# A change to a kernel

A Trainium2 kernel in raw Bass. Each change is traced through the code before it is run; then its result is given, and at the end why.

## The inputs

From the reference program:

~~~python
D_MODEL = 2048
BATCH = 1
SEQ = 256
DEPTH = 1
ATTN_WIDTH = D_MODEL // 2
HEAD_DIM_ATTN = 128
N_HEADS_ATTN = ATTN_WIDTH // HEAD_DIM_ATTN
DILATION_PATTERNS = ((128, 1), (512, 4), (2048, 16))
RET_WIDTH = D_MODEL // 2
N_HEADS_RET = 4
RET_V_DIM = RET_WIDTH // N_HEADS_RET
RET_QK_DIM = RET_V_DIM // 2
RET_CHUNK = 128
MIX_WIDTH = ATTN_WIDTH + RET_WIDTH
IN_SPLIT_SIZES = (ATTN_WIDTH, ATTN_WIDTH, ATTN_WIDTH, ATTN_WIDTH,
                  N_HEADS_RET * RET_QK_DIM, N_HEADS_RET * RET_QK_DIM, RET_WIDTH, RET_WIDTH)
IN_PROJ_WIDTH = sum(IN_SPLIT_SIZES)
IN_SPLIT_IDX = tuple(int(i) for i in np.cumsum(IN_SPLIT_SIZES)[:-1])
NORM_EPS = 1e-6
MASK_VALUE = -1e30
DEPTH_2 = 2
N_A = DEPTH_2 // 2
N_B = DEPTH_2 - N_A
A_QK_DIM = 128
A_V_DIM = 2 * A_QK_DIM
A_HEADS = D_MODEL // A_V_DIM
A_WIDTH = A_HEADS * A_V_DIM
B_HEAD_DIM = 128
B_HEADS = D_MODEL // B_HEAD_DIM
B_WIDTH = B_HEADS * B_HEAD_DIM
BLOCK = 128
NEG = -1e30
EPS = 1e-5
_drawn_inputs = setup_inputs
def setup_inputs(seed=0):
    out = dict(first_inputs(seed))
    for name, value in second_inputs(seed + 1).items():
        if name != "x":
            out[name + "_2"] = value
    return out
def setup_inputs(seed=0):
    import zlib
    import numpy as np
    out = dict(_drawn_inputs(seed))
    spreads = {}
    factors = {'norm_gain': 8.0,
     'b_ada': 3.62,
     'final_gain': 2.694,
     'b_mod_2': 5.839,
     'a_lam_k2_2': 8.0,
     'a_subln_g_2': 8.0,
     'kv_b_mod_2': 8.0}
    for name, (base, spread) in spreads.items():
        noise = np.random.default_rng([zlib.crc32(name.encode()), seed]).standard_normal(out[name].shape)
        drawn = base * np.exp(spread * noise) if base else spread * noise
        out[name] = __import__('jax').numpy.asarray(drawn.astype(out[name].dtype))
    for name, factor in factors.items():
        out[name] = (out[name] * factor).astype(out[name].dtype)
    return out
~~~

## The kernel

This version passes the check below. Parts that the changes do not touch are left out, as marked.

~~~python
import math
from contextlib import ExitStack
import numpy as np
import concourse.bass as bass
from concourse import mybir
F32 = mybir.dt.float32
F32R = mybir.dt.float32r
ALU = mybir.AluOpType
ACT = mybir.ActivationFunctionType
P = 128
D = 2048
SEQ = 256
TT = SEQ // P
KT = D // P
# ... lines 15 to 19 left out
GEMV_RING = 3
# ... lines 21 to 27 left out
WIDE = 256
QK_SCALE = HEAD ** -0.5
DILATIONS = ((128, 1), (512, 4), (2048, 16))
NEG = -1e30
FLT_MAX = 3e38
NORM_EPS = 1e-6
EPS = 1e-5
LAM_INIT = 0.8 - 0.6 * math.exp(-0.3 * 0)
DN_ALPHA = (2.0 * 2) ** 0.25
(ADA_SHIFT, ADA_SCALE, ADA_GATE, A_SHIFT, A_SCALE, A_GATE, KV_SHIFT, KV_SCALE, B_SHIFT, B_SCALE,
 B_GATE) = range(11)
MODS = 11
PAIRS = 29
PAIR_TILES = {3: 8, 4: 8, 5: 10, 6: 11, 7: 8, 8: 3, 9: 4, 10: 8, 11: 8, 12: 8, 13: 8, 14: 4, 15: 4, 16: 6, 17: 7,
              18: 3, 19: 5, 20: 4, 21: 8, 22: 3, 23: 5, 24: 4, 25: 4, 26: 3}
PAIR_STEPS = 2 * STEPS
STEP_HALVES = (2, 5, 8, 11, 14, 17, 20, 23, 25, 27, 29, 31, 33, 35, 37)
STEP_AT = [{h: s for s, h in enumerate(STEP_HALVES)}] + 2 * [{2 * s: s for s in range(1, 19)}]
ATTENTION_PAIR = (4, 14, 24)
GATE_PAIR = (5, 15, 25)
OUT_PAIR = (7, 17, 27)
NORM_PAIR = (8, 18)
COVER = 6
EARLY_IN_PAIR = 2
TILE_ROUNDS = ((0, 0), (0, 1), (0, 2), (1, 0), (1, 1), (1, 2), (0, 3), (1, 3))
BY_ACT = (1, 2, 4, 5, 7)
BY_HALVES = (0, 3, 6)
TURN_PAIR = (0, 7, 9, 17, 19, 23, 27)
FORGET_PAIR = 21
FORGET_COPY, FORGET_TURN, FORGET_SIGMOID = 4, 6, 11
FORGET_SUMS = 2
TURN_BEGINS = {6: 1, 16: 3, 22: 5, 26: 6}
TURN_ENDS = {7: 1, 17: 3, 27: 6}
GATED_ROUNDS = 6
# ... lines 62 to 69 stand in the diff
HEAD_TILES = 2 * KT
PARTED = {0: 8, 1: 8, 2: 2, 4: 2, 3: 2, 5: 2, 8: 4, 6: 8, 9: 6, 7: 8}
PART_BANKS = ({0: 0, 1: 1, 2: 2, 4: 3, 3: 2, 5: 3, 8: 2, 6: 3, 9: 2, 7: 2},
              {2: 0, 4: 1, 3: 3, 5: 2, 0: 0, 1: 1, 8: 0, 9: 1, 6: 0, 7: 1})
FRONT = [((0, 0), (1, 0)), ((2, 0), (4, 0)), ((2, 1), (4, 1)), ((0, 1), (1, 1)), ((3, 0), (3, 1)), ((5, 0), (5, 1)),
         ((8, 0), (8, 1)), ((6, 0), (6, 1))]
FRONT += [((p, kt), (q, kt)) for kt in (2, 3) for p, q in ((8, 6), (0, 1))]
FRONT += [((9, kt), (9, kt + 1)) for kt in (0, 2)]
FRONT += [((p, kt), (q, kt)) for kt in (4, 5) for p, q in ((9, 6), (0, 1))]
FRONT += [((7, kt), (7, kt + 1)) for kt in (0, 2, 4)]
FRONT += [((p, kt), (q, kt)) for kt in (6, 7) for p, q in ((0, 1), (6, 7))]
FRONT += [((q, kt), (q, kt + 1)) for q in (2, 4, 3, 5) for kt in (2, 4, 6)]
FRONT += [((p, kt), (q, kt)) for kt in range(8, KT - 2) for p, q in ((2, 4), (3, 5))]
# ... lines 83 to 94 stand in the diff
               ("a_w_in_2", 4096, 4, BY_TOKEN), ("a_w_in_2", 2048, 4, BY_UNIT), ("a_w_in_2", 0, 4, BY_UNIT),
               ("a_w_in_2", 6144, 4, BY_TOKEN), ("a_w_out_2", 0, 4, BY_TOKEN),
               ("kv_w_2", 2048, 2, BY_TOKEN), ("kv_w_2", 0, 4, BY_UNIT), ("kv_w_2", 3072, 2, BY_TOKEN),
               ("b_w_in_2", 0, 4, BY_UNIT), ("b_w_in_2", 2048, 4, BY_TOKEN), ("b_w_out_2", 0, 4, BY_TOKEN))
WEIGHT_CHUNKS = sum(n for _, _, n, _ in WEIGHT_RUNS)
UNIT_PAIRS = (11, 12, 13, 14, 20, 21, 23, 24)
UNITS_OF_PAIR = 8
UNIT_KT = KT // 2
FIRST_Q_UNIT = {1: 16, 2: 48}
VALUES_BY = {1: 11, 2: 23}
VEC_GAIN, VEC_BIAS = 0, KT
VEC_FINAL = VEC_BIAS + MODS * KT
VEC_LN_G, VEC_LN_B = VEC_FINAL + KT, VEC_FINAL + 2 * KT
VECS = VEC_FINAL + 3 * KT
GATES = (ADA_GATE, A_GATE, B_GATE)
def gemv_steps(pair):
    n = PAIR_TILES.get(pair, 0)
    first = HEAD_TILES + sum(k for p, k in PAIR_TILES.items() if p < pair)
    if pair == 4:
        return [(h, first + i) for i, h in enumerate((0, 1, 3, 4, 6, 9, 10, 12))]
    begin, end = {3: (0, 16), 5: (0, 15), 8: (1, 9), 18: (1, 9), 22: (0, 7), 9: (6, 16), 19: (5, 16)}.get(pair, (1, 14))
    return [(begin + i * ((end - begin) / n), first + i) for i in range(n)]
def evac_at(pair):
    return 4 * (pair - sum(p < pair for p in UNIT_PAIRS))
def units_before(pair):
    return UNITS_OF_PAIR * sum(p < pair for p in UNIT_PAIRS)
def unit_of(pair, h):
    g, i = divmod(h, 4)
    return units_before(pair) + 2 * g + i % 2, i // 2
def unit_place(unit):
    keys = unit // 16 % 2 == 0
    return int(keys), unit % 16, 1.0 if keys else QK_SCALE
def rounds_at(pair, h):
# ... lines 128 to 176 left out
def t_uses(units, has_probs):
    uses = []
    for pair in range(PAIRS):
        for h in range(PAIR_STEPS):
            for layer in range(3):
                at = h + PAIR_STEPS * (pair - ATTENTION_PAIR[layer])
                if at in STEP_AT[layer]:
                    s = STEP_AT[layer][at]
# ... lines 185 to 198 left out
def two_blocks(nc, a, out):
# ... lines 200 to 222 left out
    with ExitStack() as ctx:
# ... lines 224 to 227 left out
        def sem(name):
            return ctx.enter_context(nc.semaphore(name))
        resid = sb("resid", [P, TT, D])
        act_parts = sb("act_parts", [P, KT, 2, SEQ], F32R)
        act_hi, act_lo = act_parts[:, :, 0], act_parts[:, :, 1]
        with nc.sbuf_tensor("late_hi", [P, COVER - LEAD, STEP_KT, CHUNK], F32R) as late_hi, \
                nc.sbuf_tensor("rest_of_q_and_k", [P, (2 * TT - 1) * D], F32), \
                nc.sbuf_tensor("early_hi", [P, LEAD, STEP_KT, CHUNK], F32R) as early_hi:
            pass
        area = sb("area", [P, 3, TT, D])
# ... lines 238 to 242 left out
        w_lo = sb("w_lo", [P, SLOTS, STEP_KT, CHUNK], F32R)
        gw = sb("gw", [P, GEMV_RING, D])
        c_act = sb("c_act", [P, D])
        vecs = sb("vecs", [P, VECS])
        products = sb("products", [P, MODS, KT])
        mod = sb("mod", [P, MODS, KT])
        scales = sb("scales", [P, 4, KT])
        kv_shift = sb("kv_shift", [P, KT])
        qk_t = sb("qk_t", [P, 2, 4 * P])
        probs = sb("probs", [P, 4 * 384])
        probs_t = sb("probs_t", [P, 2, 4 * P])
        bias = sb("bias", [P, 2, TT * SEQ])
        neg_max = sb("neg_max", [P, 4, TT])
        den = sb("den", [P, 4, TT])
        rden = sb("rden", [P, 4, TT])
        stats = sb("stats", [P, TT, 4, 6])
        moments = sb("moments", [P, TT, 2])
        mean_sq = sb("mean_sq", [P, TT])
        square_sums = sb("square_sums", [P, TT])
        squares = sb("squares", [P, WIDE])
        chunk_squares = sb("chunk_squares", [P, TT, 4])
        most_squares = sb("most_squares", [P, TT])
        rstd = sb("rstd", [P, TT])
        minus_half = sb("minus_half", [P, TT])
        forget = sb("forget", [P, TT * FOX_HEADS])
        wf_hi = sb("wf_hi", [P, KT, FOX_HEADS], F32R)
        wf_lo = sb("wf_lo", [P, KT, FOX_HEADS], F32R)
        w_forget = probs[:, 512:512 + KT * FOX_HEADS].rearrange("p (k n) -> p k n", n=FOX_HEADS)
        ident = sb("ident", [P, P])
        neg_upto = sb("neg_upto", [P, SEQ])
        subln = sb("subln", [P, WIDE])
        b_forget = sb("b_forget", [P, FOX_HEADS])
        decay = sb("decay", [P, 2 * RET_HEADS])
# ... lines 276 to 287 stand in the diff
        bias_first = sem("bias_first")
        x_begun = [sem(f"x_begun{tt}") for tt in range(TT)]
        x_landed = [sem(f"x_landed{tt}") for tt in range(TT)]
        raw_landed = [sem(f"raw_landed{i}") for i in range(SLOTS)]
        gw_landed = [sem(f"gw_landed{i}") for i in range(GEMV_RING)]
        rows_landed = sem("rows_landed")
        bias_landed = [sem(f"bias_landed{i}") for i in range(2)]
        stored = sem("stored")
        hi_ready = sem("hi_ready")
        lo_ready = sem("lo_ready")
        half_used = sem("half_used")
        parted = sem("parted")
        evacuated = sem("evacuated")
        gated = sem("gated")
        gate_stored = sem("gate_stored")
        gate_landed = sem("gate_landed")
        mod_ready = sem("mod_ready")
        tile_done = sem("tile_done")
        head_turned = sem("head_turned")
        head_kept = sem("head_kept")
        head_mod = sem("head_mod")
        head_scaled = sem("head_scaled")
        head_shifted = sem("head_shifted")
        head_hi = sem("head_hi")
        head_lo = sem("head_lo")
        summed = sem("summed")
        measured = sem("measured")
        gemv_used = sem("gemv_used")
        t_ready = sem("t_ready")
        t_free = sem("t_free")
        turned = sem("turned")
        turned_hi = sem("turned_hi")
        turned_lo = sem("turned_lo")
        shifted = sem("shifted")
        scored = sem("scored")
        maxed = sem("maxed")
        exped = sem("exped")
        mixed = sem("mixed")
        weighed = sem("weighed")
        finished = sem("finished")
        unit_low_kept = sem("unit_low_kept")
        unit_kept = sem("unit_kept")
        dve_chain = sem("dve_chain")
        consts_ready = sem("consts_ready")
# ... lines 332 to 337 stand in the diff
        scales_ready = sem("scales_ready")
        sigmoid_to_act = sem("sigmoid_to_act")
        sigmoid_to_dve = sem("sigmoid_to_dve")
        lam_products = sem("lam_products")
        lam_exped = sem("lam_exped")
        decay_ready = sem("decay_ready")
        decay_exped = sem("decay_exped")
        decay_used = sem("decay_used")
        forget_ready = sem("forget_ready")
        forget_stored = sem("forget_stored")
        row_landed = [sem(f"row_landed{i}") for i in range(2)]
        row_masked = sem("row_masked")
        normed = sem("normed")
        resid_ready = sem("resid_ready")
        var_ready = sem("var_ready")
        root_ready = sem("root_ready")
        squared = sem("squared")
        x_squared = sem("x_squared")
        x_meaned = sem("x_meaned")
        meaned = sem("meaned")
        def spare(n):
            return probs[:, n % 3 * CHUNK:(n % 3 + 1) * CHUNK]
        chunk_squared = sem("chunk_squared")
        tile_shifted = sem("tile_shifted")
        first_hi = sem("first_hi")
        first_lo = sem("first_lo")
        tile_shifted_act = sem("tile_shifted_act")
        def wait(eng, s, value):
            if isinstance(value, int) and value <= 0:
                return
            eng.wait_ge(s, value)
        def forget_bias(u):
            return bias[:].rearrange("p a n -> p (a n)")[:, u % 2 * 384:(u % 2 + 1) * 384]
        diagonal = bias[:, 1, CHUNK - P:CHUNK]
        x_half = [slice(n * D // 2, (n + 1) * D // 2) for n in range(2)]
# ... lines 373 to 399 left out
        def row_of(v):
            return v.rearrange("(a n) -> a n", a=1).broadcast_to([P, v.shape[0]])
        def row_slot(g):
            return g % GEMV_RING
        def gemv_slot(g):
            i = row_slot(g)
            return gw[:, i].rearrange("p (t n) -> p t n", t=TT), gw_landed[i], 16 * (g // GEMV_RING + 1)
        def mod_at(g):
            return (g % 2, g // 2) if g < HEAD_TILES else (g // KT, g % KT)
        ret_qk = area[:, Q, :, 1024:2048].rearrange("p t (h c e) -> p t c h e", c=2, e=HEAD)
        def part(q, tt):
            if q in (6, 7):
                return area[:, K, tt, 1024 + (q - 6) * CHUNK:1024 + (q - 5) * CHUNK]
            which, col = (V, 1024 + (q - 8) * CHUNK) if q >= 8 else (q // 2, q % 2 * CHUNK)
            return area[:, which, tt, col:col + CHUNK]
        def part_scale(q):
            return QK_SCALE if q in (0, 1, 7) else 1.0
        def turn_bank(m, r):
            return banks[4 + r % TURN_BANKS]
        def row_places(layer):
            return area[:, K, 1], area[:, Q, 1]
        def y_place(layer):
            return V if layer else Q
        unit_low = qk_t[:].rearrange("p a (b n) -> p (a b) n", n=SEQ)
        def unit_bank(unit):
            return acc_banks[unit % 4]
        def root_at(layer, s):
            u = s - 3
            return u if 0 <= u < UNITS[layer] and is_normed(layer, u) else None
        def steps_of(pair, half):
            for layer in range(3):
                at = half + PAIR_STEPS * (pair - ATTENTION_PAIR[layer])
                if at in STEP_AT[layer]:
                    return layer, STEP_AT[layer][at]
            return None
        w_steps = a["t_steps"]
        MOD_SRC = ([(a["t_ada"], D * i) for i in range(3)] + [(a["t_mod0"], D * i) for i in range(3)]
# ... lines 437 to 442 stand in the diff
        def _(sp):
            sp.dma_start(c_row, a["c"]).then_inc(c_landed[0], 16)
            for n, landed in enumerate((x_begun[1], x_landed[1])):
                sp.dma_start(resid[:, 1, x_half[n]], a["x"][0, P:2 * P, x_half[n]]).then_inc(landed, 16)
            sp.dma_start(vecs[:], a["t_vecs"]).then_inc(vecs_landed, 16)
            def decay_load(n):
                dst, src = ((decay[:, 0:4], row_of(a["ret_decay_logit_f"][0])),
                            (decay[:, 4:8], row_of(a["ret_decay_logit_b"][0])),
                            (side[:, 0], a["t_fwd"]), (side[:, 1], a["t_bwd"]))[n]
                sp.dma_start(dst, src).then_inc(decays_landed, 16)
            def load_step(row, j):
                sp.dma_start(raw[:, j % SLOTS].rearrange("p k n -> p (k n)"), w_steps[bass.ds(row, P), :]
                             ).then_inc(raw_landed[j % SLOTS], 16)
            for k in range(FRONT_STEPS):
                if k == 0:
# ... lines 458 to 463 stand in the diff
                load_step(k * P, k)
                if k == DECAY_LOADS_AT:
                    sp.wait_ge(head_lo, KT)
                if 0 <= k - DECAY_LOADS_AT < DECAY_LOADS:
                    decay_load(k - DECAY_LOADS_AT)
                if 0 <= k - BIAS_LOADS_AT < 2:
                    i = k - BIAS_LOADS_AT
                    sp.dma_start(bias[:, i], a["t_dil"][i]).then_inc(bias_first, 16)
            with sp.Fori(0, WEIGHT_CHUNKS) as i:
                for j in range(STEPS):
                    k = FRONT_STEPS + j
                    sp.wait_ge(half_used, i * STEPS + (k - SLOTS + 1))
                    load_step(i * (STEPS * P) + k * P, j)
            for n in range(2 * TT):
                tt, cols = n // 2, slice(n % 2 * D // 2, (n % 2 + 1) * D // 2)
                sp.wait_ge(resid_ready, 2 * TT + n + 1)
                sp.dma_start(out[0, tt * P:(tt + 1) * P, cols], resid[:, tt, cols]).then_inc(stored, 16)
            sp.wait_ge(stored, 16 * 2 * TT)
        @block.gpsimd
        def _(pool):
            pool.memset(minus_half[:], -0.5).then_inc(consts_ready, 1)
            def load(g):
                dst, landed, _ = gemv_slot(g)
                if g >= GEMV_RING:
# ... lines 488 to 494 stand in the diff
                               ).then_inc(landed, 16)
                if b - 1 in GATES and k == GEMV_RING - 1:
                    store_gate(GATES.index(b - 1))
            def store_gate(layer):
                pool.wait_ge(mod_ready, GATES[layer] - 1)
                pool.dma_start(gate_rows[layer].rearrange("(p k) -> p k", p=P), mod[:, GATES[layer]]
                               ).then_inc(gate_stored, 16)
            def inverse_root(key):
                if key[0] == "head":
                    _, layer, u = key
                    n = HEAD_ROOTS[key]
                    pool.wait_ge(squared, TT * (n + 1))
                    nc.gpsimd.tensor_scalar(mean_sq[:], square_sums[:], 1.0 / WIDE, EPS if layer == 1 else NORM_EPS,
                                            ALU.mult, ALU.add).then_inc(meaned, 1)
                    pool.wait_ge(meaned, n + 1)
                elif key[0] == "x":
                    pool.wait_ge(consts_ready, 1)
                    pool.wait_ge(x_squared, 2 * TT)
                    nc.gpsimd.tensor_tensor(mean_sq[:], most_squares[:], square_sums[:], ALU.add
                                            ).then_inc(x_meaned, 1)
                    pool.wait_ge(x_meaned, 1)
                    nc.gpsimd.tensor_scalar(mean_sq[:], mean_sq[:], 1.0 / D, NORM_EPS,
                                            ALU.mult, ALU.add).then_inc(x_meaned, 1)
                    pool.wait_ge(x_meaned, 2)
                else:
                    _, layer, tt = key
                    pool.wait_ge(var_ready, TT * layer + tt + 1)
                    nc.gpsimd.tensor_tensor(rstd[:, tt:tt + 1], mean_sq[:, tt:tt + 1], minus_half[:, tt:tt + 1],
                                            ALU.pow).then_inc(root_ready, 1)
                    return
                nc.gpsimd.tensor_tensor(rstd[:], mean_sq[:], minus_half[:], ALU.pow).then_inc(root_ready, 1)
            def mask_row(u):
# ... lines 527 to 532 left out
            def loads_after(pair):
                steps = gemv_steps(pair)
                for h in range(PAIR_STEPS):
# ... lines 536 to 539 left out
                    for i, (at, g) in enumerate(steps):
                        if h <= at < h + 1 and g + GEMV_RING < MODS * KT:
# ... lines 542 to 556 left out
            pool.wait_ge(gw_landed[1], 16)
            for g in range(2, HEAD_TILES + GEMV_RING):
                if g == 4:
                    pool.wait_ge(gw_landed[0], 32)
# ... lines 561 to 571 left out
        def _(pe):
            def head():
                pe.wait_ge(ones_ready, 1)
                pe.wait_ge(c_landed[0], 16)
# ... lines 576 to 581 left out
                for r in range(TURNS):
                    if r == 4:
                        pe.wait_ge(xhat_ready[0], 2)
                        pe.wait_ge(silu_ready, 1)
# ... lines 586 to 835 left out
            def values_step(layer, s):
                units, u0, o0 = UNITS[layer], UNIT0[layer], OUT0[layer]
                if has_probs(layer, s - 2):
# ... lines 839 to 845 left out
                    for tt, (c0, c1) in enumerate(blocks(layer)):
                        for j in range((c1 - c0) // P):
                            at = j * SEQ + tt * P if layer == 0 else (tt if j == 0 else 2) * P
                            last = nc.tensor.transpose(t_bank[:, at:at + P], src[:, c0 + j * P:c0 + (j + 1) * P],
                                                       ident[:])
                    last.then_inc(t_ready, 1)
                if 0 <= s - 3 < units and out_of(layer, s - 3) is not None:
# ... lines 853 to 866 left out
                    for tt in range(TT):
                        keys = TT if layer == 0 else tt + 1
                        for j in range(keys):
                            at = j * SEQ + tt * P if layer == 0 else (tt if j == 0 else 2) * P
                            last = nc.tensor.matmul(o_bank[:, tt * w:(tt + 1) * w], pt[:, at:at + P],
# ... lines 872 to 898 left out
                for h in range(PAIR_STEPS):
                    half(FORGET_PAIR, h)
                    if h == FORGET_TURN:
                        forget_turn()
            head()
            for n in range(PAIR_STEPS * ATTENTION_PAIR[0]):
                front_step(n)
            attention_pair(4)
            attention_pair(5)
            attention_pair(6)
            begun_pair(7)
            tiled_pair(8)
            normed_pair(2, 0)
            for p in range(10, 14):
                plain_pair(p)
            attention_pair(14)
            attention_pair(15)
            attention_pair(16)
            begun_pair(17)
            tiled_pair(18)
            normed_pair(4, 1)
            plain_pair(20)
            forget_pair()
            plain_pair(22)
            begun_pair(23)
            attention_pair(24)
            attention_pair(25)
            attention_pair(26)
            begun_pair(27)
            last_pair(PAIRS - 1)
        @block.scalar
        def _(act):
# ... lines 931 to 936 stand in the diff
                wait(act, half_used, half + (1 - LEAD))
                nc.scalar.copy(w_hi[:, b], raw[:, j % SLOTS]).then_inc(hi_ready, 1)
            def chunk_halves(i, scale, chunk, js):
                for j in js:
                    split_high(i * (STEPS * scale) + (STEPS * chunk + j), j,
                               i * (16 * scale) + 16 * (chunk + 1))
            def decay_powers(n):
                act.wait_ge(decay_ready, 1)
                act.wait_ge(decays_landed, 16 * DECAY_LOADS)
                act.wait_ge(evacuated, evac_at(5))
                wait(act, decay_used, n)
                nc.scalar.activation(decay_table(n), side[:, 0], ACT.Exp, scale=decay[:, n:n + 1])
                nc.scalar.activation(decay_other(n), side[:, 1], ACT.Exp,
                                     scale=decay[:, 4 + n:5 + n]).then_inc(decay_exped, 1)
            def keep(dst_of, scale):
                def copy_out(i, p0, c):
                    for tt in range(TT):
                        nc.scalar.activation(dst_of(i, p0, c, tt), acc_banks[2 * c + tt][:], ACT.Copy,
                                             scale=scale).then_inc(evacuated, 1)
                return copy_out
            def silu_gate(layer):
                def copy_out(i, p0, c):
                    if p0 == GATE_PAIR[0]:
                        act.wait_ge(decay_used, RET_HEADS)
                    for tt in range(TT):
                        wait(act, gated, i * 4 + (8 * layer + 4 * (p0 - GATE_PAIR[layer]) + 2 * c + tt - 1))
                        nc.scalar.activation(side[:, tt], acc_banks[2 * c + tt][:], ACT.Silu).then_inc(evacuated, 1)
                return copy_out
            def split_early(p, h):
                act.wait_ge(raw_landed[h], 16 * (2 * p + 1))
                nc.scalar.copy(early_hi[:, h], raw[:, h]).then_inc(hi_ready, 1)
            def split_late(p, n):
# ... lines 969 to 1030 left out
            def pair(i, p0, copy_out):
                for h in range(PAIR_STEPS):
# ... lines 1033 to 1055 left out
                    if (p0, h) == LAMBDA_AT:
# ... lines 1057 to 1100 left out
            def gate_rows_of(layer):
                act.wait_ge(weighed, OUT0[layer] + OUTS[layer])
                act.wait_ge(gate_stored, 16 * (layer + 1))
                act.dma_start(area[:, K, 0], row_of(gate_rows[layer])).then_inc(gate_landed, 16)
            def norm_rows(layer):
                gain, shift = row_places(layer)
                act.wait_ge(weighed, OUT0[layer] + OUTS[layer])
                act.dma_start(gain, row_of(a["final_gain"] if layer == 0 else a["ln_g_2"][layer - 1])
                              ).then_inc(rows_landed, 16)
                if layer:
                    act.dma_start(shift, row_of(a["ln_b_2"][layer - 1])).then_inc(rows_landed, 16)
# ... lines 1112 to 1139 left out
            def values_step(layer, s):
# ... lines 1141 to 1145 left out
                    wait(act, weighed, o0 + h - 1 if h >= 2 else o0)
                    nc.scalar.copy(probs_t[:, h % 2, 0:w], t_bank[:, 0:w]).then_inc(t_free, 1)
                u = s - 3
                if 0 <= u < UNITS[layer] and is_normed(layer, u):
                    act.wait_ge(weighed, OUT0[layer] + out_of(layer, u) + 1)
                    for tt in range(TT):
                        wait(act, squared, TT * HEAD_ROOTS["head", layer, u] + tt)
                        nc.scalar.activation(squares[:],
                                             o_bank[:, tt * WIDE:(tt + 1) * WIDE], ACT.Square,
                                             accum_out=square_sums[:, tt:tt + 1]).then_inc(squared, 1)
            def first_bias(layer):
                act.wait_ge(maxed, 2 * (UNIT0[layer - 1] + UNITS[layer - 1]))
                if layer == 1:
                    for i in range(2):
                        act.dma_start(bias[:, i, 0:384], a["t_diff"][i]).then_inc(bias_landed[i], 16)
                else:
                    act.dma_start(diagonal, a["t_causal"][:, 0:P]).then_inc(bias_landed[0], 16)
            def load_row(u):
                act.wait_ge(forget_stored, 32)
                act.dma_start(forget_bias(u), row_of(forget_sums[u])).then_inc(row_landed[u % 2], 16)
            def sigmoid_exp(n, cols):
                act.wait_ge(sigmoid_to_act, 2 * n + 1)
                nc.scalar.activation(ls[:, 2, 0:cols], ls[:, 1, 0:cols], ACT.Exp).then_inc(sigmoid_to_dve, 1)
            def sigmoid_ln(n, cols):
                act.wait_ge(sigmoid_to_act, 2 * n + 2)
                nc.scalar.activation(ls[:, 4, 0:cols], ls[:, 3, 0:cols], ACT.Ln).then_inc(sigmoid_to_dve, 1)
            def lambda_loads():
                act.wait_ge(turned_lo, TURNS * 2)
                for n, name in enumerate(("a_lam_q1_2", "a_lam_q2_2", "a_lam_k1_2", "a_lam_k2_2")):
                    act.dma_start(probs[:, n * HEAD:(n + 1) * HEAD], row_of(a[name][0])).then_inc(lambda_landed, 16)
                act.dma_start(subln[:], row_of(a["a_subln_g_2"][0])).then_inc(lambda_landed, 16)
            def forget_loads():
                act.wait_ge(weighed, OUT0[1] + OUTS[1])
# ... lines 1179 to 1187 stand in the diff
                    return nc.scalar.activation(c_act[:, n * CHUNK:(n + 1) * CHUNK], banks[4 + n][:], ACT.Silu)
                def square_half(n):
                    nc.scalar.activation(area[:, Q, 0, x_half[n]], resid[:, 0, x_half[n]], ACT.Square,
                                         accum_out=half_sums[n][:, 0:1]).then_inc(x_squared, 1)
                spread_silu(0)
                act.wait_ge(x_begun[0], 16)
                square_half(0)
                spread_silu(1)
                spread_silu(2)
# ... lines 1197 to 1202 stand in the diff
                                         ).then_inc(xhat_ready[0], 1)
            def head_kt(kt):
                act.wait_ge(head_scaled, kt + 1)
                act.wait_ge(head_kept, kt // 2 + 1)
                src = area[:, Q, :, kt * P:(kt + 1) * P]
                scale, shift = scales[:, 0, kt:kt + 1], mod[:, ADA_SHIFT, kt:kt + 1]
                nc.scalar.activation(act_hi[:, kt].rearrange("p (t n) -> p t n", t=TT), src, ACT.Identity,
                                     scale=scale, bias=shift).then_inc(head_hi, 1)
                wait(act, head_lo, kt - 1)
                nc.scalar.activation(side[:, kt % 2, 0:SEQ].rearrange("p (t n) -> p t n", t=TT), src, ACT.Identity,
                                     scale=scale, bias=shift).then_inc(head_shifted, 1)
            def head_step(n):
                split_high(n, n, 16 * (n // SLOTS + 1))
            act.wait_ge(consts_ready, 1)
            nc.scalar.activation(lam[:, 7:8], minus_half[:, 0:1], ACT.Silu)
            head_x()
            def head_keep(r):
                act.wait_ge(head_turned, r + 1)
                nc.scalar.copy(area[:, Q, :, 2 * r * P:2 * (r + 1) * P],
                               banks[r][:].rearrange("p (t n) -> p t n", t=TT)).then_inc(head_kept, 1)
            for r in range(2):
                head_keep(r)
            head_step(0)
            head_keep(2)
            head_kt(0)
            head_step(1)
            for r in range(3, TURNS):
                head_keep(r)
            def keep_part(n):
                for q in closed_at(n, 0):
                    act.wait_ge(half_used, n + 1)
                    for tt in range(TT):
                        nc.scalar.activation(part(q, tt), banks[2 * bank_of(q, 0) + tt][:], ACT.Copy,
                                             scale=part_scale(q)).then_inc(parted, 1)
            def front():
                for m in range(2, FRONT_STEPS + LEAD):
                    n = m - LEAD
                    at = divmod(n, PAIR_STEPS)
                    step = steps_of(*at)
                    if n >= 0:
                        keep_part(n)
                    if step:
                        scores_step(*step)
                    head_step(m)
# ... lines 1247 to 1254 stand in the diff
                        if SHIFT_AT[kt] == m:
                            head_kt(kt)
            def keep_at(which, first, scale=1.0, col=0):
                return keep(lambda i, p0, c, tt: area[:, which, tt, bass.ds(
                    i * (2 * CHUNK) + (col + (2 * (p0 - first) + c) * CHUNK), CHUNK)], scale)
            front()
            pair(0, 5, silu_gate(0))
            pair(0, 6, silu_gate(0))
            norm_rows(0)
            gate_rows_of(0)
            first_bias(1)
            pair(0, 7, None)
            pair(0, 8, None)
            turn_tiles(2, 1, mod[:, A_SHIFT])
            pair(0, 9, keep_at(V, 9))
            pair(0, 10, keep_at(V, 9))
            pair(0, 11, None)
            pair(0, 12, None)
            lambda_loads()
            pair(0, 13, None)
            pair(0, 14, None)
            pair(0, 15, silu_gate(1))
            pair(0, 16, silu_gate(1))
            first_bias(2)
            gate_rows_of(1)
            norm_rows(1)
            forget_loads()
            pair(0, 17, None)
            pair(0, 18, None)
            turn_tiles(4, 2, kv_shift[:])
            pair(0, 19, keep_at(V, 19))
            pair(0, 20, None)
# ... lines 1287 to 1290 left out
            pair(0, 23, None)
            pair(0, 24, None)
            pair(0, 25, silu_gate(2))
            pair(0, 26, silu_gate(2))
            norm_rows(2)
            gate_rows_of(2)
            pair(0, 27, None)
            last_pair(PAIRS - 1)
        @block.vector
        def _(dve):
            chain = [0]
            def link(ins):
                chain[0] += 1
                ins.then_inc(dve_chain, 1)
                dve.wait_ge(dve_chain, chain[0])
            def chunk_halves(i, scale, chunk, js):
                for j in js:
                    dve.wait_ge(hi_ready, i * (STEPS * scale) + (STEPS * chunk + j + 1))
                    nc.vector.tensor_tensor(w_lo[:, j % SLOTS], raw[:, j % SLOTS],
                                            w_hi[:, j % LEAD].bitcast(F32), ALU.subtract).then_inc(lo_ready, 1)
            def split_early(p, h):
                dve.wait_ge(hi_ready, PAIR_STEPS * p + h + 1)
                nc.vector.tensor_tensor(w_lo[:, h], raw[:, h], early_hi[:, h].bitcast(F32), ALU.subtract
                                        ).then_inc(lo_ready, 1)
            def split_late(p, n):
                dve.wait_ge(hi_ready, PAIR_STEPS * p + STEPS + COVER + n + 1)
                nc.vector.tensor_tensor(w_lo[:, COVER + n], raw[:, COVER + n], late_hi[:, n].bitcast(F32), ALU.subtract
                                        ).then_inc(lo_ready, 1)
            def split_low(n):
                j = n % STEPS
                dve.wait_ge(hi_ready, n + 1)
                nc.vector.tensor_tensor(w_lo[:, j % SLOTS], raw[:, j % SLOTS], w_hi[:, j % LEAD].bitcast(F32),
                                        ALU.subtract).then_inc(lo_ready, 1)
# ... lines 1324 to 1330 stand in the diff
                                               op1=ALU.add, accum_out=products[:, b, k:k + 1]
                                               ).then_inc(gemv_used, 1)
            def head_finish(kt):
                dve.wait_ge(gemv_used, 2 * kt + 2)
                nc.vector.tensor_tensor(
                    mod[:, ADA_SHIFT:ADA_SCALE + 1, kt:kt + 1], products[:, ADA_SHIFT:ADA_SCALE + 1, kt:kt + 1],
                    vecs[:, VEC_BIAS:VEC_BIAS + 2 * KT].rearrange("p (b k) -> p b k", b=2)[:, :, kt:kt + 1],
                    ALU.add).then_inc(head_mod, 1)
                dve.wait_ge(head_mod, kt + 1)
                nc.vector.scalar_tensor_tensor(
                    out=scales[:, 0, kt:kt + 1], in0=mod[:, ADA_SCALE, kt:kt + 1], scalar=1.0,
                    in1=vecs[:, VEC_GAIN + kt:VEC_GAIN + kt + 1], op0=ALU.add, op1=ALU.mult).then_inc(head_scaled, 1)
            def head_low(kt):
                dve.wait_ge(head_hi, kt + 1)
                dve.wait_ge(head_shifted, kt + 1)
                nc.vector.tensor_tensor(act_lo[:, kt], side[:, kt % 2, 0:SEQ], act_hi[:, kt].bitcast(F32),
                                        ALU.subtract).then_inc(head_lo, 1)
            def head():
                nc.vector.memset(ones, 1.0).then_inc(ones_ready, 1)
                for n, landed in enumerate((x_begun[1], x_landed[1])):
                    dve.wait_ge(landed, 16)
                    x = resid[:, 1, x_half[n]]
                    nc.vector.tensor_tensor_reduce(out=area[:, Q, 1, x_half[n]], in0=x, in1=x, scale=1.0, scalar=0.0,
                                                   op0=ALU.mult, op1=ALU.add, accum_out=half_sums[n][:, 1:2]
                                                   ).then_inc(x_squared, 1)
                dve.wait_ge(root_ready, 1)
                nc.vector.tensor_scalar(area[:, Q, 1], resid[:, 1], rstd[:, 1:2], None, ALU.mult
                                        ).then_inc(xhat_ready[1], 1)
                gemv_step(0)
                gemv_step(1)
                dve.wait_ge(vecs_landed, 16)
                head_finish(0)
                split_low(0)
# ... lines 1364 to 1380 left out
            def front():
                for m in range(2, FRONT_STEPS + LEAD):
# ... lines 1383 to 1390 left out
                    for kt in range(1, KT):
                        if LOW_AT[kt] == m:
# ... lines 1393 to 1399 left out
                    for at, g in gemv_steps(p):
                        if h <= at < h + 1:
# ... lines 1402 to 1451 left out
            def last_pair(p0):
                c = 1
                first_col = slice(D - 2 * CHUNK, D - CHUNK)
# ... lines 1455 to 1480 left out
                half_row = [slice(n * D // 2, (n + 1) * D // 2) for n in range(2)]
                cols = slice(D - CHUNK, D)
# ... lines 1483 to 1509 left out
            def pair(p, take=None):
                gemv = gemv_steps(p)
                for h in range(PAIR_STEPS):
# ... lines 1513 to 1526 left out
                    for at, g in gemv:
                        if h <= at < h + 1:
# ... lines 1529 to 1537 left out
                    if (p, h) == LAMBDA_AT:
# ... lines 1539 to 1603 left out
            def square_most():
# ... lines 1605 to 1607 left out
                link(nc.vector.tensor_scalar(most_squares[:], most_squares[:], 1.0 / D, NORM_EPS, ALU.mult, ALU.add))
            def norm_pair_end(layer, m, n, shift, scale):
                p0 = NORM_PAIR[layer]
                cols = slice(D - CHUNK, D)
# ... lines 1612 to 1634 left out
                def spread_tile(tt):
                    if layer == 0:
                        dve.wait_ge(measured, tt + 1)
                        nc.vector.scalar_tensor_tensor(out=mean_sq[:, tt:tt + 1], in0=chunk_squares[:, tt, 3:4],
                                                       scalar=1.0 / D, in1=most_squares[:, tt:tt + 1], op0=ALU.mult,
# ... lines 1640 to 1645 left out
                def norm_half(tt, n):
                    dve.wait_ge(root_ready, ROOTS["norm", layer, tt] + 1)
                    y, r = resid[:, tt, n * D // 2:(n + 1) * D // 2], rstd[:, tt:tt + 1]
# ... lines 1649 to 1896 left out
INPUTS = ["x", "c", "ret_decay_logit_f", "ret_decay_logit_b", "final_gain", "c_2", "ln_g_2", "ln_b_2",
          "a_lam_q1_2", "a_lam_k1_2", "a_lam_q2_2", "a_lam_k2_2", "a_subln_g_2", "kv_b_f_2"]
def weight_steps(inputs):
    w_in = np.asarray(inputs["w_in"])[0]
    out = np.empty((FRONT_STEPS + WEIGHT_CHUNKS * STEPS, P, STEP_KT * CHUNK), np.float32)
    for n, units in enumerate(FRONT):
        for i, (q, kt) in enumerate(units):
            col = q * CHUNK + (0 if q < 6 else 2 * D - 6 * CHUNK)
            out[n, :, i * CHUNK:(i + 1) * CHUNK] = w_in[kt * P:(kt + 1) * P, col:col + CHUNK]
    at = FRONT_STEPS
    for name, col, chunks, order in WEIGHT_RUNS:
        w = np.asarray(inputs[name]).reshape(D, -1)[:, col:col + chunks * CHUNK]
# ... lines 1909 to 1912 left out
        out[at:at + chunks * STEPS] = w.reshape(chunks * STEPS, P, STEP_KT * CHUNK)
        at += chunks * STEPS
    return out.reshape(-1, STEP_KT * CHUNK)
def laid_out(inputs):
    def gate_last(a):
        gate = a[..., 2 * D:].reshape(a.shape[:-1] + (P, KT)).swapaxes(-1, -2)
        return np.concatenate([a[..., :2 * D], gate.reshape(a.shape[:-1] + (D,))], axis=-1)
# ... lines 1920 to 1924 left out
    forget = np.asarray(inputs["kv_w_2"])[:, 2 * D:].reshape(KT, P, FOX_HEADS).transpose(1, 0, 2)
# ... lines 1926 to 1928 left out
def kernel(**inputs):
# ... lines 1930 to 1935 left out
    aps = {name: nc.dram_tensor(f"in_{name}", v.shape, mybir.dt.from_np(v.dtype), kind="ExternalInput").ap()
           for name, v in arrays.items()}
    out = nc.dram_tensor("out_0", (1, SEQ, D), F32, kind="ExternalOutput").ap()
# ... lines 1939 to 1941 left out
~~~

## The check

Each version is built for the chip and then run in the instruction-level simulator with its race detector on. The run must end, and the outputs must be finite and agree with the reference within bounds. A version can fail by a data race, a semaphore race, a deadlock, NaN or inf, wrong values, a read of memory that it has not written, or a refusal by the build. The simulator fills memory that was never written with NaN and refuses most reads of bytes that still belong to an earlier tile. The race detector takes semaphore waits and drains, with what follows from them, as order. Queue order serves between TensorE's matmuls and transposes, except in the row-tile case below; on another engine it does not order a compute instruction's write after an earlier compute instruction's read, whatever the distance. It also counts as data races, when nothing orders them, two engines on one PSUM bank and 32-partition quadrant, reads included; two matmuls from different row tiles of one tiling mode into one bank and quadrant; and two Pool instructions in which different Q7 cores both read or both write the same 16 partitions, the cores being counted from each operand's start partition. A wait on an engine's compute instruction covers its earlier compute instructions. Most reads of SBUF or PSUM bytes last written under another tensor's name are refused, padding included.

## Change 1, to the kernel above

~~~diff
--- before.py
+++ after.py
@@ -62,8 +62,9 @@
 TURN_END_AT = 2
 NORM_ROW_AT = {(10, 3): (0, 0), (10, 10): (0, 1), (20, 3): (1, 0), (20, 10): (1, 1)}
 SQUARES_AT = {(7, 11): 0, (8, 3): 1, (8, 12): 2}
-LAMBDA_AT, C_AT = (13, 6), (4, 15)
+LAMBDA_AT = (13, 6)
 DECAY_BEGIN, DECAY_EXP, DECAY_MIDDLE, DECAY_LN, DECAY_END = (4, 13), (4, 14), (4, 15), (5, 0), (5, 1)
+C_STORED_WITH = 8
 DECAY_TABLE_AT = {(5, 3): 0, (5, 4): 1, (5, 5): 2, (5, 6): 3}
 SPLIT_FORGET_AT = (17, 10)
 FIRST_PAIR = 3
@@ -83,12 +84,12 @@
 FRONT += [((2, 14), (4, 14)), ((2, 15), (3, 14)), ((4, 15), (5, 14)), ((3, 15), (5, 15))]
 FRONT += [((q, kt), (q, kt + 1)) for q in (0, 1, 8, 9, 6, 7) for kt in range(PARTED[q], KT, 2)]
 FRONT_STEPS = len(FRONT)
-HEAD_LEAD, LEAD_STEPS = 4, 24
+HEAD_LEAD, LEAD_STEPS = 6, 24
 ROW_AT = {4: 4, 5: 5, 6: 6, 7: 8, 8: 10, 9: 12, 10: 14, 11: 15, 12: 17, 13: 19, 14: 21, 15: 22}
 ROW_AT.update({g: 24 + int((g - 16) * 1.65) for g in range(16, HEAD_TILES)})
-LOW_AT = {1: 2, 2: 6, 3: 9, 4: 13, 5: 16, 6: 21, 7: 23}
+LOW_AT = {1: 2, 2: 7, 3: 9, 4: 13, 5: 16, 6: 21, 7: 23}
 LOW_AT.update({kt: ROW_AT[2 * kt + 1] + 2 for kt in range(8, KT)})
-SHIFT_AT = {1: 2, 2: 6, 3: 10, 4: 14, 5: 18, 6: 22, 7: 25}
+SHIFT_AT = {1: 2, 2: 7, 3: 10, 4: 14, 5: 18, 6: 22, 7: 25}
 SHIFT_AT.update({kt: ROW_AT[2 * kt + 1] + 2 for kt in range(8, KT)})
 BY_TOKEN, BY_UNIT = range(2)
 WEIGHT_RUNS = (("w_in", 3072, 2, BY_TOKEN), ("w_in", 6144, 2, BY_TOKEN), ("w_out", 0, 4, BY_TOKEN),
@@ -276,12 +277,15 @@
         ls = sb("ls", [P, 7, TT * FOX_HEADS])
         lam = sb("lam", [P, 8])
         forget_rows = squares[0:FOX_HEADS]
+        next_c = squares[0:KT, 0:P]
         side = sb("side", [P, 2, CHUNK])
         banks = [psum(f"bank{i}", [P, CHUNK]) for i in range(8)]
         acc_banks, t_bank, s_banks, o_bank = banks[0:4], banks[4], banks[5:7], banks[7]
         ident_landed = sem("ident_landed")
         vecs_landed = sem("vecs_landed")
         c_landed = [sem(f"c_landed{i}") for i in range(2)]
+        c_begun = sem("c_begun")
+        c_stored = sem("c_stored")
         decays_landed = sem("decays_landed")
         lambda_landed = sem("lambda_landed")
         forget_landed = sem("forget_landed")
@@ -332,6 +336,7 @@
         forget_split = sem("forget_split")
         forget_copied = sem("forget_copied")
         silu_ready = sem("silu_ready")
+        next_silu = sem("next_silu")
         ones_ready = sem("ones_ready")
         c_spread = sem("c_spread")
         xhat_ready = [sem(f"xhat_ready{tt}") for tt in range(TT)]
@@ -437,6 +442,7 @@
                    + [(a["t_kv_mod"], D * i) for i in range(2)] + [(a["t_mod1"], D * i) for i in range(3)])
         DECAY_LOADS, DECAY_LOADS_AT, BIAS_LOADS_AT = 4, 60, 56
         gate_rows = nc.dram_tensor("gate_rows", (3, D), F32, kind="Internal").ap()
+        next_silus = nc.dram_tensor("next_silus", (D,), F32, kind="Internal").ap()
         forget_sums = nc.dram_tensor("forget_sums", (FOX_HEADS, 384), F32, kind="Internal").ap()
         block = ctx.enter_context(nc.Block())
         @block.sync
@@ -458,6 +464,10 @@
                     sp.wait_ge(gw_landed[0], 16)
                 if k == 2:
                     sp.wait_ge(gw_landed[2], 16)
+                if k == 5:
+                    sp.wait_ge(gw_landed[1], 32)
+                if k == 6:
+                    sp.wait_ge(gw_landed[2], 32)
                 if k < LEAD_STEPS:
                     wait(sp, lo_ready, k - HEAD_LEAD + 1)
                 wait(sp, half_used, k - SLOTS + 1)
@@ -488,7 +498,11 @@
                     pool.wait_ge(gemv_used, g - GEMV_RING + 1)
                 if g == 3 * KT + GEMV_RING - 1:
                     pool.wait_ge(gemv_used, 3 * KT)
-                    pool.dma_start(c_act[:], row_of(a["c_2"][0])).then_inc(c_landed[1], 16)
+                    pool.wait_ge(c_stored, 16)
+                    pool.dma_start(c_act[:], row_of(next_silus)).then_inc(c_landed[1], 16)
+                if g == C_STORED_WITH:
+                    pool.wait_ge(next_silu, 1)
+                    pool.dma_start(next_silus.rearrange("(k p) -> k p", p=P), next_c).then_inc(c_stored, 16)
                 b, k = mod_at(g)
                 src, row = MOD_SRC[b]
                 pool.dma_start(dst, src[row + k * P:row + (k + 1) * P].rearrange("p (t n) -> p t n", t=TT)
@@ -931,6 +945,7 @@
             for n, landed in enumerate((x_begun[0], x_landed[0])):
                 act.dma_start(resid[:, 0, x_half[n]], a["x"][0, 0:P, x_half[n]]).then_inc(landed, 16)
             act.dma_start(ident[:], a["t_ident"]).then_inc(ident_landed, 16)
+            act.dma_start(next_c, a["c_2"].rearrange("a (k p) -> (a k) p", p=P)).then_inc(c_begun, 16)
             def split_high(half, j, landed):
                 b = j % LEAD
                 act.wait_ge(raw_landed[j % SLOTS], landed)
@@ -1179,9 +1194,6 @@
                 act.dma_start(w_forget.rearrange("p k n -> p (k n)"), a["t_forget"]).then_inc(forget_landed, 16)
                 act.dma_start(b_forget[:], row_of(a["kv_b_f_2"])).then_inc(forget_landed, 16)
                 act.dma_start(neg_upto[:], a["t_neg_upto"]).then_inc(forget_landed, 16)
-            def silu_of_c(n):
-                act.wait_ge(c_landed[n - 1], 16)
-                nc.scalar.activation(c_act[:], c_act[:], ACT.Silu).then_inc(silu_ready, 1)
             def head_x():
                 def spread_silu(n):
                     act.wait_ge(c_spread, n + 1)
@@ -1197,6 +1209,8 @@
                 act.wait_ge(x_landed[0], 16)
                 square_half(1)
                 spread_silu(3).then_inc(silu_ready, 1)
+                act.wait_ge(c_begun, 16)
+                nc.scalar.activation(next_c, next_c, ACT.Silu).then_inc(next_silu, 1)
                 act.wait_ge(root_ready, 1)
                 for x in x_half:
                     nc.scalar.activation(area[:, Q, 0, x], resid[:, 0, x], ACT.Copy, scale=rstd[:, 0:1]
@@ -1247,8 +1261,6 @@
                     if step:
                         exp_step(*step)
                         values_step(*step)
-                    if at == C_AT:
-                        silu_of_c(2)
                     if at == DECAY_EXP:
                         sigmoid_exp(0, 2 * RET_HEADS)
                     for kt in range(1, KT):
@@ -1324,7 +1336,10 @@
             def gemv_step(g):
                 b, k = mod_at(g)
                 w, landed, count = gemv_slot(g)
-                dve.wait_ge(silu_ready, 1 if b <= ADA_GATE else 2)
+                if b <= ADA_GATE:
+                    dve.wait_ge(silu_ready, 1)
+                else:
+                    dve.wait_ge(c_landed[1], 16)
                 dve.wait_ge(landed, count)
                 nc.vector.tensor_tensor_reduce(out=w, in0=w, in1=c_act[:].rearrange("p (t n) -> p t n", t=TT),
                                                scale=1.0, scalar=0.0, op0=ALU.mult,
~~~

### Trace

1. The hunks, in order.
   - Constants: `C_AT` goes, `C_STORED_WITH = 8` comes.
   - `HEAD_LEAD` goes from 4 to 6. `LOW_AT[2]` and `SHIFT_AT[2]` go from 6 to 7.
   - New view `next_c = squares[0:KT, 0:P]` (16 partitions, 128 columns), and new semaphores `c_begun`, `c_stored`, `next_silu`.
   - New DRAM tensor `next_silus`, shape (2048,).
   - SP: new waits at k == 5 (`gw_landed[1]` to 32) and k == 6 (`gw_landed[2]` to 32).
   - Pool: load 50 now waits on `c_stored` and reads `next_silus`. Load 8 first stores `next_c`.
   - ACT: a DMA of `c_2` into `next_c`, an in-place Silu in `head_x`, and `silu_of_c` with its call removed.
   - DVE: `gemv_step` waits on `c_landed[1]` for b > 2 instead of `silu_ready` at 2.

2. Layout of the new path. `a["c_2"].rearrange("a (k p) -> (a k) p", p=P)` turns (1, 2048) into 16 rows of 128, and `next_c` has that shape. The store uses `"(k p) -> k p"`, so element 128k + p returns to its own place. `row_of(next_silus)` then broadcasts 2048 values over the 128 rows of `c_act`. The old path broadcast `c_2[0]` and applied Silu on every row, so the values are the same. Partitions come from dim 0, starting at 0. ACT may read and write SBUF in place, and Silu is already used by `spread_silu`.

3. Who writes `next_c` before each read? The DMA writes it with `.then_inc(c_begun, 16)`. ACT runs `act.wait_ge(c_begun, 16)`, then Silu with `.then_inc(next_silu, 1)`. Pool runs `pool.wait_ge(next_silu, 1)`, then stores with `.then_inc(c_stored, 16)`. Pool later runs `pool.wait_ge(c_stored, 16)` before reading DRAM. The Trainium skill's DMA page says that one queue does not order a DMA behind another's write and that the full count of 16 does; 16 is what is waited for. Each semaphore has one producer, so no other increment can meet these waits.

4. Can Pool's wait at load 8 hang? Load 8 needs `gemv_used` at 6. DVE starts `gemv_step(0)` only after its `root_ready` wait in `head`, so the x root already stands earlier in Pool's order. ACT's `next_silu` increment comes before its own `act.wait_ge(root_ready, 1)` and depends only on the c_2 DMA and the spread instructions. No cycle runs through it.

5. Overwriting `c_act` at load 50. `mod_at` gives b = g % 2 below 32, and b = 2 for 32 to 47. Steps 0 to 47 therefore read the first vector, and step 48 is the first with b = 3. The DMA follows `pool.wait_ge(gemv_used, 3 * KT)`, that is 48, so all old reads are complete. Step 48 waits for `c_landed[1]` at 16. By `PAIR_TILES`, pair 3 takes 32 to 39, pair 4 takes 40 to 47, and pair 5 starts at 48. Load 50 follows step 47, so nothing it needs lies behind step 48.

6. Waits lost with `silu_of_c`: ACT no longer waits on `c_landed[1]` at (4, 15), and `silu_ready` stays at 1. The printed waits on `silu_ready` are for 1 (PE, and DVE for b ≤ 2). With no ACT write to `c_act` left there, DVE's direct wait on the DMA is the right one.

7. Does the store's read of `squares` race with a later write? The printed later writer is ACT's Square in `values_step`, `nc.scalar.activation(squares[:], ...)`, for normed units. In layer 0 those should be the retention heads. Their decay tables are made at (5, 3) to (5, 6), so the write falls late in pair 5 or after. ACT has no direct link to `c_stored`. The route left is Pool's `c_stored` wait, the `c_act` DMA, then DVE step 48 at (5, 0). DVE's later `lo_ready` increments feed the PE, and ACT's splits wait on `half_used`, several halves after step 48 by then. Its `weighed` wait gives another route through the PE. The read is ordered before the write, provided PE waits on `lo_ready` as that name implies; those PE lines are left out.

8. Is another early tensor view inside `squares`? `ones`, `c_row` and `half_sums` are defined in left-out lines. `c_row` holds 2048 values and cannot fit in 256 columns. Pool adds `most_squares` and `square_sums` for the x root, which points to those two as `half_sums`. The place of `ones` is not printed, so no fault can be based on it.

9. SP's new waits. Tile 4 is slot 1's second load, count 16 × (4 // 3 + 1) = 32. Tile 5 is slot 2's second, also 32. Tile 7 into slot 1 waits for `gemv_used` at 5, hence after step 4 has itself waited for 32, so increments of different loads cannot be confused.
   For a hang: loads 4 and 5 need `gemv_used` at 2 and 3. Raw steps 0 to 4 are free of these waits, and `lo_ready` is not asked for until k = 6 (value 1). `head_kt(1)` and `head_low(1)` at m = 2 already need weight rows 2 and 3, so steps 2 and 3 run by then using raw steps already issued. Row 5 runs at m = 5, where raw step 5 needs tile 4 only. The order is acyclic.

10. `HEAD_LEAD = 6` weakens `wait(sp, lo_ready, k - HEAD_LEAD + 1)`. Does a raw slot get overwritten early? `wait(sp, half_used, k - SLOTS + 1)` remains and guards reuse: PE consumption of a step comes after both its parts. The first use of slots 4 and 5 is merely sooner. Whether the head borrows raw storage is in left-out lines.

11. Moving kt = 2 to m = 7. The first use of kt 2 is `FRONT[8]`, whose high part is split at a later m. ACT at m = 7 does `head_step(7)` and then `head_kt(2)`. That split waits only for earlier halves, which use kt 0 and 1. `head_scaled` at 3 needs rows 4 and 5, at m = 4 and 5. `side[:, 0]` is reused after `wait(act, head_lo, 1)`. `head_low(2)` at DVE m = 7 waits for `head_hi` and `head_shifted` at 3, both reachable. At m = 10 step 8 can run with kt 2 ready, and the last kt keeps its old place.

12. Three semaphores and an 8 KiB DRAM tensor are small growth, and `next_c` takes no new SBUF. No fault follows from the printed lines. The riskiest access is the borrowed `squares` block, closed by `pool.wait_ge(c_stored, 16)` and the chain through `dve.wait_ge(c_landed[1], 16)`. The remaining doubt is in hidden aliases of the head. A pass is forecast.

Verdict before the run: it passes the check (chance of passing: 82 in 100).

### Result

The version passed the check. It also gave the right result on a Trainium2 chip.

## Why change 1 passed

A near version deadlocked:

~~~text
DeadlockException: Deadlock detected!
simulate(): machine quiescent with 33 timeline(s) still parked — deadlock:
  core 0 I-1018: parked on SemWait { wait: SyncWait { sync_type: semaphore, id: 130, ant_name: Some("lo_ready"), wait_mode: sem_ge_imm, wait_value: Some(12), wait_reg: None }, receive_overhead_ns: 29 }
  core 0 I-11170: parked on SemWait { wait: SyncWait { sync_type: semaphore, id: 124, ant_name: Some("gw_landed2"), wait_mode: sem_ge_imm, wait_value: Some(48), wait_reg: None }, receive_overhead_ns: 7 }
~~~

From that version to this one:

~~~diff
--- before.py
+++ after.py
@@ -1210,4 +1210,6 @@
                 square_half(1)
                 spread_silu(3).then_inc(silu_ready, 1)
+                act.wait_ge(c_begun, 16)
+                nc.scalar.activation(next_c, next_c, ACT.Silu).then_inc(next_silu, 1)
                 act.wait_ge(root_ready, 1)
                 for x in x_half:
~~~

The new path is a chain across engines: ACT loads and turns `next_c`, Pool stores it, and Pool broadcasts it into `c_act`. It could most easily break at `pool.wait_ge(next_silu, 1)`, which Pool meets before issuing gemv load 8. The line that keeps it right is `nc.scalar.activation(next_c, next_c, ACT.Silu).then_inc(next_silu, 1)`, placed after `act.wait_ge(c_begun, 16)` and before ACT's `root_ready` wait.

The near version lacks exactly that wait and that Silu, so `next_silu` stays 0 and Pool never issues load 8. Load 8 uses slot 8 % 3 = 2 with count 16 × (8 // 3 + 1) = 48, which matches the message's `gw_landed2` wait for 48. The parked instruction is likely DVE's gemv step 8. DVE then makes no further low parts, so the `lo_ready` wait for 12 also stays; which engine holds that wait is not named.

The rule is from the code: a wait needs its increment to be reachable. The DMA ordering through full counts of 16 is from the Trainium skill's DMA page. Later, `c_stored` and `dve.wait_ge(c_landed[1], 16)` order the DRAM read and the use of `c_act`.

The trace in hindsight. The forecast was right. Steps 3 and 4 decided it: they found the increment of `next_silu` and its reachability before Pool's wait.

Step 4, "depends only on the c_2 DMA and the spread instructions": false; ACT also passes `consts_ready`, `x_begun[0]` and `x_landed[0]` first. These are fed by Pool's early memset and by ACT's own earlier loads, so no cycle follows.

Step 11, "That split waits only for earlier halves": false; `split_high` also waits on `raw_landed`.

Steps 7, 8 and 10 rested on left-out lines: which units are normed, whether PE waits on `lo_ready`, where `ones` and `half_sums` lie, and whether the head borrows raw slots. The pass settles these for the simulator, and the chip run gave the right result.

To carry over. When a change puts a new semaphore wait in front of a ring of loads on one engine, find every instruction whose increment the wait counts and check that every wait before those instructions can be met without the loads held back.
